# A change to a kernel

A Trainium2 kernel in Tile. Each change is traced through the code before it is run; then its result is given, and at the end why.

## The reference

~~~python
import math
import jax, jax.numpy as jnp
from jax import lax
import numpy as np
D_MODEL = 2048
BATCH = 1
SEQ = 512
DEPTH = 1
SGU_WIDTH = D_MODEL // 2
SGU_CHUNK = 128
SGU_GROUPS = 8
SGU_GROUP_DIM = SGU_WIDTH // SGU_GROUPS
HY_WIDTH = D_MODEL // 2
HY_ORDER = 2
HY_SHORT = 3
HY_EMB = 33
HY_BANDS = (HY_EMB - 1) // 2
HY_FILTER_HIDDEN = 64
HY_DIRS = 2
HY_DECAY_TARGET = 1e-2
HY_FAST_DECAY = 0.3
HY_SLOW_DECAY = 1.5
HY_FILTER_INIT_SCALE = 0.05
N_BRANCHES = 2
D_FF = 4 * D_MODEL
IN_WIDTH = 2 * SGU_WIDTH + (HY_ORDER + 1) * HY_WIDTH + N_BRANCHES * D_MODEL
N_MOD = 6
DEEPNORM_ALPHA = (2.0 * DEPTH) ** 0.25
DEEPNORM_BETA = (8.0 * DEPTH) ** -0.25
LN_EPS = 1e-5
kernel_name = "hybrid_gmlp_hyena_deepnorm_adaln_block"
def layer_norm(x, g, b):
    xf = x.astype(jnp.float32)
    mu = jnp.mean(xf, axis=-1, keepdims=True)
    var = jnp.mean(jnp.square(xf - mu), axis=-1, keepdims=True)
    y = (xf - mu) * lax.rsqrt(var + LN_EPS) * g.astype(jnp.float32) + b.astype(jnp.float32)
    return y.astype(x.dtype)
def spatial_gating(u, v, ln_g, ln_b, w_s, b_s):
    bsz, s, _ = v.shape
    n_chunks = s // SGU_CHUNK
    vn = layer_norm(v, ln_g, ln_b).reshape(bsz, n_chunks, SGU_CHUNK, SGU_GROUPS, SGU_GROUP_DIM)
    mixed = jnp.einsum('gqp,bnpgc->bnqgc', w_s, vn) + b_s.T[None, None, :, :, None]
    return u * mixed.reshape(bsz, s, SGU_WIDTH)
def short_conv(z, w, b):
    s = z.shape[1]
    pad = HY_SHORT // 2
    zp = jnp.pad(z, ((0, 0), (pad, HY_SHORT - 1 - pad), (0, 0)))
    return sum(w[j] * zp[:, j:j + s] for j in range(HY_SHORT)) + b
def hyena_filters(L, w1, b1, w2, b2, freq, w3):
    f32 = jnp.float32
    t = jnp.linspace(0.0, 1.0, L, dtype=f32)[:, None]
    omega = 2.0 * math.pi * jnp.arange(L, dtype=f32)[:, None] / L
    bands = jnp.linspace(1e-4, HY_BANDS - 1, HY_BANDS, dtype=f32)[None, :]
    feats = jnp.concatenate([t, jnp.cos(bands * omega), -jnp.sin(bands * omega)], axis=-1)
    fr = freq.astype(f32)
    h = jnp.sin(fr * (feats @ w1.astype(f32) + b1.astype(f32)))
    h = jnp.sin(fr * (h @ w2.astype(f32) + b2.astype(f32)))
    h = h @ w3.astype(f32)
    min_decay = math.log(HY_DECAY_TARGET) / HY_SLOW_DECAY
    max_decay = math.log(HY_DECAY_TARGET) / HY_FAST_DECAY
    deltas = jnp.abs(jnp.linspace(min_decay, max_decay, HY_WIDTH, dtype=f32))
    window = jnp.exp(-t * deltas)
    return h.reshape(L, HY_DIRS, HY_ORDER, HY_WIDTH) * window[:, None, None, :]
def two_sided_spectrum(h_fwd, h_bwd):
    L, ch = h_fwd.shape
    k = jnp.concatenate([h_fwd.at[0].add(h_bwd[0]), jnp.zeros((1, ch), h_fwd.dtype), h_bwd[:0:-1]], axis=0)
    return jnp.fft.rfft(k, axis=0)
def fft_long_conv(u, k_spec, skip):
    L = u.shape[1]
    uf = u.astype(jnp.float32)
    y = jnp.fft.irfft(jnp.fft.rfft(uf, n=2 * L, axis=1) * k_spec[None], n=2 * L, axis=1)[:, :L]
    return (y + uf * skip.astype(jnp.float32)).astype(u.dtype)
def hyena(z, conv_w, conv_b, w1, b1, w2, b2, freq, w3, skip):
    z = short_conv(z, conv_w, conv_b)
    v, x1, x2 = jnp.split(z, HY_ORDER + 1, axis=-1)
    filt = hyena_filters(z.shape[1], w1, b1, w2, b2, freq, w3)
    y = v
    for n, gate in enumerate((x1, x2)):
        k_spec = two_sided_spectrum(filt[:, 0, n], filt[:, 1, n])
        y = gate * fft_long_conv(y, k_spec, skip[n])
    return y
def setup_inputs(seed: int = 0) -> dict:
    key = jax.random.key(seed)
    keys = iter(jax.random.split(key, 40))
    D = D_MODEL
    L = DEPTH
    def nrm(shape, scale):
        return jax.random.normal(next(keys), shape, jnp.float32) * scale
    return {
        "x": nrm((BATCH, SEQ, D), 1.0),
        "c": nrm((BATCH, D), 1.0),
        "w_ada": nrm((L, D, N_MOD * D), 0.5 * D ** -0.5),
        "b_ada": nrm((L, N_MOD * D), 0.02),
        "w_in": nrm((L, D, IN_WIDTH), D ** -0.5),
        "b_in": nrm((L, IN_WIDTH), 0.02),
        "sgu_ln_g": 1.0 + nrm((L, SGU_WIDTH), 0.05),
        "sgu_ln_b": nrm((L, SGU_WIDTH), 0.02),
        "sgu_w": nrm((L, SGU_GROUPS, SGU_CHUNK, SGU_CHUNK), SGU_CHUNK ** -0.5),
        "sgu_b": 1.0 + nrm((L, SGU_GROUPS, SGU_CHUNK), 0.1),
        "hy_conv_w": nrm((L, HY_SHORT, (HY_ORDER + 1) * HY_WIDTH), HY_SHORT ** -0.5),
        "hy_conv_b": nrm((L, (HY_ORDER + 1) * HY_WIDTH), 0.02),
        "hy_w1": nrm((L, HY_EMB, HY_FILTER_HIDDEN), HY_EMB ** -0.5),
        "hy_b1": nrm((L, HY_FILTER_HIDDEN), 0.1),
        "hy_w2": nrm((L, HY_FILTER_HIDDEN, HY_FILTER_HIDDEN), HY_FILTER_HIDDEN ** -0.5),
        "hy_b2": nrm((L, HY_FILTER_HIDDEN), 0.1),
        "hy_freq": 1.0 + nrm((L, HY_FILTER_HIDDEN), 0.1),
        "hy_w3": nrm((L, HY_FILTER_HIDDEN, HY_DIRS * HY_ORDER * HY_WIDTH), HY_FILTER_INIT_SCALE * HY_FILTER_HIDDEN ** -0.5),
        "hy_skip": nrm((L, HY_ORDER, HY_WIDTH), 0.5),
        "w_branch_a": nrm((L, SGU_WIDTH, D), DEEPNORM_BETA * SGU_WIDTH ** -0.5),
        "w_branch_b": nrm((L, HY_WIDTH, D), DEEPNORM_BETA * HY_WIDTH ** -0.5),
        "w_o": nrm((L, D, D), DEEPNORM_BETA * D ** -0.5),
        "b_o": nrm((L, D), 0.02),
        "ln1_g": 1.0 + nrm((L, D), 0.05),
        "ln1_b": nrm((L, D), 0.02),
        "w_m1": nrm((L, D, D_FF), DEEPNORM_BETA * D ** -0.5),
        "b_m1": nrm((L, D_FF), 0.02),
        "w_m2": nrm((L, D_FF, D), DEEPNORM_BETA * D_FF ** -0.5),
        "b_m2": nrm((L, D), 0.02),
        "ln2_g": 1.0 + nrm((L, D), 0.05),
        "ln2_b": nrm((L, D), 0.02),
    }
def reference(x, c, w_ada, b_ada, w_in, b_in, sgu_ln_g, sgu_ln_b, sgu_w, sgu_b,
              hy_conv_w, hy_conv_b, hy_w1, hy_b1, hy_w2, hy_b2, hy_freq, hy_w3, hy_skip,
              w_branch_a, w_branch_b, w_o, b_o, ln1_g, ln1_b,
              w_m1, b_m1, w_m2, b_m2, ln2_g, ln2_b):
    split_pts = [SGU_WIDTH, 2 * SGU_WIDTH, 2 * SGU_WIDTH + (HY_ORDER + 1) * HY_WIDTH]
    cond = jax.nn.silu(c)
    for l in range(DEPTH):
        mod = (cond @ w_ada[l] + b_ada[l])[:, None, :]
        sh1, sc1, g1, sh2, sc2, g2 = jnp.split(mod, N_MOD, axis=-1)
        h = x * (1.0 + sc1) + sh1
        z = h @ w_in[l] + b_in[l]
        z_u, z_v, z_h, z_g = jnp.split(z, split_pts, axis=-1)
        y_a = spatial_gating(jax.nn.gelu(z_u, approximate=False), jax.nn.gelu(z_v, approximate=False),
                             sgu_ln_g[l], sgu_ln_b[l], sgu_w[l], sgu_b[l]) @ w_branch_a[l]
        y_b = hyena(z_h, hy_conv_w[l], hy_conv_b[l], hy_w1[l], hy_b1[l], hy_w2[l], hy_b2[l],
                    hy_freq[l], hy_w3[l], hy_skip[l]) @ w_branch_b[l]
        gate_a, gate_b = jnp.split(jax.nn.sigmoid(z_g), N_BRANCHES, axis=-1)
        mix = (gate_a * y_a + gate_b * y_b) @ w_o[l] + b_o[l]
        x = layer_norm(DEEPNORM_ALPHA * x + g1 * mix, ln1_g[l], ln1_b[l])
        h = x * (1.0 + sc2) + sh2
        f = jnp.square(jax.nn.relu(h @ w_m1[l] + b_m1[l])) @ w_m2[l] + b_m2[l]
        x = layer_norm(DEEPNORM_ALPHA * x + g2 * f, ln2_g[l], ln2_b[l])
    return x
_drawn_inputs = setup_inputs
def setup_inputs(seed=0):
    import zlib
    import numpy as np
    out = dict(_drawn_inputs(seed))
    spreads = {}
    factors = {'b_ada': 7.731,
     'b_in': 8.0,
     'sgu_ln_g': 64.0,
     'sgu_ln_b': 200.0,
     'sgu_b': 64.0,
     'hy_conv_w': 2.674,
     'hy_conv_b': 8.0,
     'hy_w1': 4.505,
     'hy_b1': 8.0,
     'hy_w2': 3.888,
     'hy_b2': 8.0,
     'hy_freq': 8.0,
     'hy_w3': 3.717,
     'hy_skip': 2.926,
     'b_o': 45.618,
     'ln1_b': 2.839,
     'b_m1': 8.0,
     'b_m2': 8.0,
     'ln2_b': 2.772}
    for name, (base, spread) in spreads.items():
        noise = np.random.default_rng([zlib.crc32(name.encode()), seed]).standard_normal(out[name].shape)
        drawn = base * np.exp(spread * noise) if base else spread * noise
        out[name] = __import__('jax').numpy.asarray(drawn.astype(out[name].dtype))
    for name, factor in factors.items():
        out[name] = (out[name] * factor).astype(out[name].dtype)
    return out
~~~

## The kernel

This version passes the check below. Parts that the changes do not touch are left out, as marked.

~~~python
import math
from contextlib import ExitStack
import numpy as np
import concourse.bass as bass
import concourse.tile as tile
from concourse import mybir
from concourse._compat import with_exitstack
from concourse.masks import make_identity
F32 = mybir.dt.float32
F32R = mybir.dt.float32r
AF = mybir.ActivationFunctionType
OP = mybir.AluOpType
PSUM = bass.MemoryType.PSUM
DRAM = bass.MemoryType.DRAM
P = 128
D = 2048
L = 512
KC = D // P
W = 1024
FF = 8192
SLAB = 8
NSLAB = FF // (SLAB * P)
HID = 64
EMB = 33
# ... lines 25 to 33 left out
def block_kernel(ctx: ExitStack, tc: tile.TileContext, t):
    nc = tc.nc
    const = ctx.enter_context(tc.tile_pool(name="const", bufs=1))
    heap = ctx.enter_context(tc.tile_pool(name="heap", bufs=39))
    actp = ctx.enter_context(tc.tile_pool(name="actp", bufs=KC))
    wts = ctx.enter_context(tc.tile_pool(name="wts", bufs=3))
    small = ctx.enter_context(tc.tile_pool(name="small", bufs=2))
    dram = ctx.enter_context(tc.tile_pool(name="dram", bufs=1, space=DRAM))
    psum = ctx.enter_context(tc.tile_pool(name="psum", bufs=8, space=PSUM))
    ALL = slice(0, L)
    HALVES = slice(0, L // 2), slice(L // 2, L)
    def slot(name, dt=F32):
        return heap.tile([P, 512], dt, name=name, tag="slot")
    def slot_pair(name):
        return slot(name + "h", F32R), slot(name + "l", F32R)
    def act_pair(kc):
        both = actp.tile([P, 1024], F32R, name=f"act{kc}", tag="act")
        return both[:, 0:512], both[:, 512:1024]
    def bank(name):
        return psum.tile([P, 512], F32, name=name, tag="bank")
    def f32(ap):
        return ap.bitcast(F32)
    def load(dst, src):
        nc.sync.dma_start(dst, src)
        return dst
# ... lines 59 to 90 stand in the diff
            if w is None:
                self.done = True
                return
            raw = wts.tile([P, 1024], F32, name="wraw", tag="wraw")
            load(raw, w[cg, kp])
            self.raw.append((raw, (w.name, cg, kp)))
        def take(self, w, cg, kp):
            while self.raw and len(self.ready) <= self.ahead:
                raw, what = self.raw.pop(0)
                hi = wts.tile([P, 1024], F32R, name="whi", tag="whi")
                lo = wts.tile([P, 1024], F32R, name="wlo", tag="wlo")
                split(raw, hi, lo)
                self.ready.append((hi, lo, what))
                self.load()
            hi, lo, what = self.ready.pop(0)
            assert what == (w.name, cg, kp), (what, w.name, cg, kp)
            return hi, lo
    weights = Weights()
    background = []
    def dense_steps(out, w, cg, pairs, act, tok=ALL, by_token=False, stages=None, tail=False):
        n = tok.stop - tok.start
        full = [bank(f"d{i}") for i in range(4)]
        out.extend(b[:, :n] for b in full)
        def products(i, kp, hi, lo):
            for j in range(2):
                kc = 2 * kp + j
                ah, al = act[kc]
                first, last = kc == 0, kc == 2 * pairs - 1
# ... lines 119 to 129 left out
        kept = []
        for kp in range(pairs):
# ... lines 132 to 151 left out
    def dense(*args, **kw):
        out = []
        for _ in dense_steps(out, *args, **kw):
            pass
        return out
# ... lines 157 to 166 left out
    def cload(name, shape):
        return load(const.tile(list(shape), F32, name="c_" + name), t[name])
    hw1 = cload("hw1", (EMB, HID))
    featT = load(slot("featT")[:EMB], t["featT"])
    hcol = cload("hcol", (HID, 3))
    hw2 = cload("hw2", (HID, HID))
    bada = cload("bada", (P, 6, KC))
    cond = const.tile([P, D], F32, name="cond")
    for h in range(4):
        c_ = slice(512 * h, 512 * (h + 1))
# ... lines 177 to 179 left out
    inv_d = const.tile([P, 1], F32, name="inv_d")
    nc.vector.memset(inv_d, 1.0 / D)
    mean4 = const.tile([P, P], F32, name="mean4")
    nc.vector.memset(mean4, 1.0 / 512.0)
    dots = const.tile([P, 6, KC, 2], F32, name="dots")
    mod = const.tile([P, 6, KC], F32, name="mod")
    class Modulation:
        def __init__(self, order, room=lambda: 0):
            self.order, self.raw, self.room = [(m, kc, h) for m, kc in order for h in range(2)], [], room
        def load(self):
            early = sum(r[0] for r in self.raw)
            more = early < min(self.room(), 8)
            if self.order and (more or len(self.raw) - early < 3):
                m, kc, h = self.order.pop(0)
                if more:
                    raw = actp.tile([P, 1024], F32, name="araw", tag="act")
                else:
                    raw = wts.tile([P, 1024], F32, name="araw", tag="araw")
                load(raw, t["ada"][m, kc, h])
                self.raw.append((more, raw, m, kc, h))
        def step(self):
            _, raw, m, kc, h = self.raw.pop(0)
            nc.vector.scalar_tensor_tensor(raw, raw, 1.0, cond[:, 1024 * h:1024 * (h + 1)], op0=OP.mult,
                                           op1=OP.mult, accum_out=dots[:, m, kc, h:h + 1])
            if len(self.raw) < 8:
                self.load()
# ... lines 206 to 212 stand in the diff
        def __init__(self, w, x, hid, out):
            self.out = out[:HID]
            ps = bank("flt")
            nc.tensor.matmul(ps[:HID], w, x, start=True, stop=True)
            nc.scalar.activation(self.out, ps[:HID], AF.Identity, bias=hfb[:, hid:hid + 1], scale=hcol[:, 2:3])
        def finish(self):
            s, k, x = self.out, slot("sine_k")[:HID], slot("sine_x")[:HID]
            nc.vector.tensor_scalar(k, s, 1.0 / TWO_PI, MAGIC, op0=OP.mult, op1=OP.add)
            for c in (C1, C2, C3):
                nc.vector.tensor_scalar(x, k, -MAGIC, -c, op0=OP.add, op1=OP.mult)
                nc.vector.tensor_tensor(s, s, x, op=OP.add)
            nc.vector.tensor_scalar(s, s, math.pi, -math.pi, op0=OP.min, op1=OP.max)
            nc.scalar.activation(s, s, AF.Sin)
            return s
    def table(name, tiles):
        out = [load(slot(name), t[name][i]) for i in range(tiles)]
        def columns(k):
            return out[k // 4][:, k % 4 * P:(k % 4 + 1) * P]
        return columns
    class Forward:
        def __init__(self, src, cs):
            self.src, self.cs = src, cs
        def minus(self, out, a, b):
            if self.cs:
                nc.vector.scalar_tensor_tensor(out, a, -1.0, b, op0=OP.mult, op1=OP.add)
            else:
                nc.vector.tensor_tensor(out, a, b, op=OP.subtract)
        def even(self):
            ee = bank("f_ee")
            nc.tensor.matmul(ee, fc(4 * self.cs), self.src[0], start=True, stop=True)
            self.e0, self.ea = slot("bf_e0"), slot("bf_ea")
            nc.scalar.copy(self.e0, ee)
            self.eo = bank("f_eo")
            nc.tensor.matmul(self.eo, fc(4 * self.cs + 1), self.src[2], start=True, stop=True)
        def odd(self):
            self.o = []
            for cols in ((2, 3), (6, 8)) if self.cs == 0 else ((6, 7), (2, 9)):
                o = bank("f_o")
                for i, k in enumerate(cols):
                    nc.tensor.matmul(o, fc(k), self.src[2 * i + 1], start=(i == 0), stop=(i == 1))
                self.o.append(o)
        def sums(self, tiles):
            nc.vector.tensor_tensor(self.ea, self.e0, self.eo, op=OP.add)
            self.minus(self.e0, self.e0, self.eo)
            for half, e in enumerate((self.ea, self.e0)):
                o = self.o[half]
                nc.vector.tensor_tensor(tiles[half], e, o, op=OP.add)
                self.minus(tiles[2 + half], e, o)
# ... lines 261 to 315 stand in the diff
        hi, lo = act_pair(kc)
        sc, sh = mod[:, 1, kc:kc + 1], mod[:, 0, kc:kc + 1]
        nc.scalar.activation(hi, xt, AF.Identity, bias=sh, scale=sc)
# ... lines 319 to 383 stand in the diff
            n = 8 * which + 4 * hf + i
            z, y = slot("hz"), slot("hy")
            nc.scalar.activation(z, ps[i], AF.Identity, bias=bin_c[:, 16 + n:17 + n], scale=1.0)
            nc.scalar.activation(y, ps[i], AF.Identity, bias=cb[:, n:n + 1], scale=hcw[:, n, 1:2])
            nc.vector.scalar_tensor_tensor(y[:, 1:], z[:, :L - 1], hcw[:, n, 0:1], y[:, 1:],
                                           op0=OP.mult, op1=OP.add)
            nc.vector.scalar_tensor_tensor(y[:, :L - 1], z[:, 1:], hcw[:, n, 2:3], y[:, :L - 1],
# ... lines 391 to 396 stand in the diff
            nc.tensor.transpose(ps[:, i * P:(i + 1) * P], src[i].rearrange("c (p k) -> c k p", k=4)[:, cl, :], ident)
        x = slot("tok")
        nc.scalar.copy(x, ps)
        dst.append(x)
    class Conv:
        def __init__(self, o, hf):
            self.o, self.hf, self.u, self.c, self.s, self.k = o, hf, [], [], [], []
        def odd(self):
            self.fw = [Forward(self.u, cs) for cs in range(2)]
            got = []
            for cs in range(2):
                one, three, x, y = bank("f_1"), bank("f_3"), slot("odd"), slot("odd")
                nc.tensor.matmul(three, fc(4 * cs + 3), self.u[3], start=True, stop=True)
                nc.scalar.copy(x, three)
                nc.tensor.matmul(one, fc(4 * cs + 2), self.u[1], start=True, stop=True)
                nc.vector.tensor_tensor(y, one, x, op=OP.add)
                nc.vector.tensor_tensor(x, one, x, op=OP.subtract)
                got.append((y, x))
            (ca, sb), (sa, cb) = got
            self.fw[0].o, self.fw[1].o = (ca, cb), (sa, sb)
        def even(self, cs):
            fw, out = self.fw[cs], (self.c, self.s)[cs]
            fw.even()
# ... lines 420 to 427 stand in the diff
            ck, sk = self.k[i]
            c_, s_, x = self.c[i], self.s[i], slot("prod")
            nc.vector.tensor_tensor(x, s_, sk, op=OP.mult)
            nc.vector.tensor_tensor(sk, c_, sk, op=OP.mult)
            nc.vector.tensor_tensor(c_, c_, ck, op=OP.mult)
            nc.vector.tensor_tensor(s_, s_, ck, op=OP.mult)
            nc.vector.tensor_tensor(c_, c_, x, op=OP.subtract)
            nc.vector.tensor_tensor(s_, s_, sk, op=OP.add)
        def fold(self, part):
            def both(a, b):
                s = slot("sum")
                nc.vector.tensor_tensor(s, a, b, op=OP.add)
                nc.vector.tensor_tensor(a, a, b, op=OP.subtract)
                return s, a
            if part < 2:
                x = (self.c, self.s)[part]
                a, am = both(x[0], x[2])
                b, bm = both(x[1], x[3])
            if part == 0:
                self.ce, self.co = both(a, b)
                self.ca, self.cb = am, bm
            elif part == 1:
                self.so, self.se = both(am, bm)
                self.sa, self.sb = a, b
            else:
                x1, x3 = both(self.ca, self.sb)
                y1, y3 = both(self.sa, self.cb)
                self.y = (self.ce, self.se), (x1, y1), (self.co, self.so), (x3, y3)
    COLUMN = 0, 2, 1, 3
    def inverse(y, cl, gate, dst):
        ps = bank("inv")
        for cs in range(2):
            nc.tensor.matmul(ps, ic(4 * cs + COLUMN[cl]), y[cl][cs], start=(cs == 0), stop=(cs == 1))
# ... lines 461 to 472 stand in the diff
        bh, bl = slot_pair("B")
        split(gate, bh, bl)
        Bp.append((bh, bl))
    def do(f, *args):
        return lambda: f(*args)
    c1, c2 = [Conv(0, hf) for hf in range(2)], [Conv(1, hf) for hf in range(2)]
    xg = [], []
    def into(conv, src):
        return {1: [do(to_tokens, src, cl, conv.u) for cl in range(2)],
                2: [do(to_tokens, src, cl, conv.u) for cl in range(2, 4)],
                3: [do(conv.odd)], 4: [do(conv.even, 0), do(conv.fetch, 0)], 5: [do(conv.even, 1), do(conv.fetch, 1)],
                6: [do(conv.times, 0), do(conv.fetch, 2)], 7: [do(conv.times, 1), do(conv.fetch, 3)]}
    def between(conv):
        return {0: [do(conv.times, 2)], 1: [do(conv.times, 3)], 2: [do(conv.fold, 0)], 3: [do(conv.fold, 1)],
                4: [do(conv.fold, 2)]}
    def out_of(conv, gate, dst, after):
        return {1: [do(to_tokens, gate, cl, dst) for cl in range(2)],
                2: [do(to_tokens, gate, cl, dst) for cl in range(2, 4)],
                3: [lambda: [inverse(conv.y, cl, dst[cl], got) for cl in (0, 2)]],
                4: [lambda: [inverse(conv.y, cl, dst[cl], got) for cl in (1, 3)], lambda: after.u.extend(dst)],
                6: [do(after.odd)], 7: [do(after.even, 0)]}
    def merged(*parts):
        out = {}
        for p_ in parts:
            for k, v in p_.items():
# ... lines 498 to 523 stand in the diff
        for i in range(4):
            n = 40 + 16 * branch + 4 * cg + i
            s_ = slot("sg")
# ... lines 527 to 535 stand in the diff
            mix.append(sg[i])
    zv = [[None, None] for _ in range(4)]
    mv = const.tile([P, 4, 2], F32, name="mv")
    st = const.tile([P, 4, 2, 6], F32, name="st")
    for hf in range(2):
        bb = load(slot("bvb"), t["b_v"][hf:hf + 1].broadcast_to([P, 512]))
        ps = dense(t["w_in"], 2 + hf, 8, h1, by_token=True)
        for i in range(4):
            zv[i][hf] = slot(f"zv{i}{hf}")
            nc.vector.tensor_tensor(zv[i][hf], ps[i], bb, op=OP.add)
        for i in range(4):
            nc.scalar.activation(zv[i][hf], zv[i][hf], AF.Gelu)
        for i in range(4):
            nc.vector.bn_stats(st[:, i, hf], zv[i][hf])
    def normed():
        for i in range(4):
            nc.vector.bn_aggr(mv[:, i], st[:, i])
        return rstd_of(mv[:, :, 1])
    def norm_rows(hf):
        return [load(slot("sln"), t[n][hf:hf + 1].broadcast_to([P, 512])) for n in ("sgu_g", "sgu_lb")]
    def norm(hf, i):
        (lg, lb), z = ln_rows[hf], zv[i][hf]
        nc.vector.tensor_scalar(z, z, mv[:, i, 0:1], rv[:, i:i + 1], op0=OP.subtract, op1=OP.mult)
        nc.vector.tensor_tensor(z, z, lg, op=OP.mult)
        nc.vector.tensor_tensor(z, z, lb, op=OP.add)
    def rows(hf):
# ... lines 562 to 565 left out
        ps = bank("mix")
# ... lines 567 to 573 left out
    mixed = [], []
# ... lines 575 to 577 left out
    stages = {1 + i: [do(norm, 0, i)] for i in range(4)}
    stages.update({5: [do(norm, 1, 0)], 6: [do(norm, 1, 1), do(rows, 0)], 7: [do(norm, 1, 2), do(norm, 1, 3)]})
    sg = gate(0, 0, stages)
    for hf in range(2):
        stages = {k: [do(spatial, k // 3, i, mixed[k // 3]) for i in (2 * (k % 3) - 2, 2 * (k % 3) - 1)]
# ... lines 583 to 585 left out
        ps = dense(t["w_in"], hf, 8, h1, stages=stages)
# ... lines 587 to 598 left out
    for cg in range(4):
        if cg:
            sg = gate(0, cg)
        ps = dense(t["w_a"], cg, 4, Ap,
                   stages={k: [do(parts, 3 * k + j) for j in range(3)] for k in range(4)} if cg == 3 else None)
# ... lines 604 to 610 left out
    for kc in range(12, KC):
        parts(kc)
    class Norm:
# ... lines 614 to 616 left out
        def first(self, chunks):
# ... lines 618 to 626 left out
        def add(self, chunks, fresh=False, tok=ALL):
# ... lines 628 to 638 left out
        def sums(self, tok):
            ps = bank("ln_ps")
            for k, acc in enumerate((self.s, self.s2)):
                for i in range(2):
                    c0 = tok.start + i * P
                    nc.tensor.matmul(ps[:, 2 * k + i:2 * k + i + 1], acc[:, c0:c0 + P], inv_d, start=True, stop=True)
            m = small.tile([P, 4], F32, name="ln_m", tag="ln_m")
            nc.vector.tensor_copy(m, ps[:, 0:4])
            v = small.tile([P, 2], F32, name="ln_v", tag="ln_v")
            nc.vector.tensor_mul(v, m[:, 0:2], m[:, 0:2])
            nc.vector.tensor_tensor(v, m[:, 2:4], v, op=OP.subtract)
            nc.vector.tensor_scalar(v, v, 0.0, None, op0=OP.max)
            r = rstd_of(v)
            nc.vector.scalar_tensor_tensor(m[:, 0:2], m[:, 0:2], -1.0, r, op0=OP.mult, op1=OP.mult)
            self.cols = r, m
# ... lines 654 to 672 left out
    gbo, a2, s2, ag, ab = (lnc[:, i] for i in range(5))
# ... lines 674 to 687 left out
    def add_to(ln, ps, gate_, cg, count, tok=ALL):
# ... lines 689 to 717 left out
    for cg in range(4):
        stages = {2: [do(residual, 4 * cg + i) for i in range(4)]}
# ... lines 720 to 735 left out
    def hidden(ps, n0, f, tok=ALL):
# ... lines 737 to 757 left out
    w1, w2 = t["w_m1"], t["w_m2"]
    n1 = SLAB // 4
    for s in range(NSLAB):
        f = []
        for cg in range(n1):
# ... lines 763 to 768 left out
            else:
                stages = {k: [do(skip_path, 2 * k + j) for j in range(2)] for k in range(8)} if n0 == 4 else None
# ... lines 771 to 776 left out
        for cg in range(3):
            stages = {}
            if cg == 1:
                stages = {2: [do(first_group, ln2)], 3: [(lambda n=n: ln2.shifted(r1[n])) for n in range(4, 8)]}
            if cg == 2:
                stages = {k: [(lambda n=n: ln2.shifted(r1[n])) for n in range(8 + 2 * k, 10 + 2 * k)] for k in range(4)}
            add_to(ln2, dense(w2, 4 * s + cg, SLAB // 2, f, stages=stages), g2, cg, cg > 0)
        add_to(ln2, dense(w2, 4 * s + 3, SLAB // 2, f, HALVES[0], tail=True), g2, 3, True, HALVES[0])
        ps = dense(w2, 4 * s + 3, SLAB // 2, f, HALVES[1], tail=True,
                   stages={1: [do(ln2.sums, HALVES[0])], "tail": [do(ln2.spread, HALVES[0])] + [
# ... lines 787 to 798 left out
def _transforms():
# ... lines 800 to 803 left out
    fwd = np.zeros((3, 128, 512), np.float32)
# ... lines 805 to 809 left out
    return fwd, inv
def _features():
# ... lines 812 to 815 left out
    arg = (bands * omega).astype(f)
    feats = np.concatenate([tt, np.cos(arg), -np.sin(arg)], axis=-1).astype(f)
    lo, hi = math.log(1e-2) / 1.5, math.log(1e-2) / 0.3
    deltas = np.abs(np.linspace(lo, hi, W)).astype(f)[None, :]
    win = np.exp((-tt * deltas).astype(f)).astype(f)
    return np.ascontiguousarray(feats.T), win
def _blocks(w, pairs_last=True):
    k, n = w.shape
    a = w.reshape(k // 256, 2, 128, n // 512, 512).transpose(3, 0, 2, 1, 4)
    return np.ascontiguousarray(a).reshape(n // 512, k // 256, 128, 1024)
def _layout(x, c, w_ada, b_ada, w_in, b_in, sgu_ln_g, sgu_ln_b, sgu_w, sgu_b,
            hy_conv_w, hy_conv_b, hy_w1, hy_b1, hy_w2, hy_b2, hy_freq, hy_w3, hy_skip,
            w_branch_a, w_branch_b, w_o, b_o, ln1_g, ln1_b,
            w_m1, b_m1, w_m2, b_m2, ln2_g, ln2_b):
    con = np.ascontiguousarray
    col = lambda v: con(v.reshape(-1, 128).T)
    feats, win = _features()
    fwd, inv = _transforms()
# ... lines 834 to 840 stand in the diff
    a["skip"] = con(hy_skip[0].reshape(2, 2, 512))
    a["xT"] = con(x[0].T).reshape(KC, 128, L)
    a["ada"] = con(w_ada[0].T.reshape(6, KC, 128, 2, 1024).transpose(0, 1, 3, 2, 4))
    a["bada"] = con(b_ada[0].reshape(6, KC, 128).transpose(2, 0, 1))
    a["w_in"] = _blocks(w_in[0])
    a["bin"] = col(b_in[0])
    a["b_v"] = con(b_in[0][W:2 * W]).reshape(2, 512)
    cw = np.concatenate([hy_conv_w[0], hy_conv_b[0][None]], axis=0)
    a["hcw"] = con(cw.reshape(4, 24, 128).transpose(2, 1, 0))
    a["sgu_g"], a["sgu_lb"] = con(sgu_ln_g[0]).reshape(2, 512), con(sgu_ln_b[0]).reshape(2, 512)
    a["sgu_w"] = con(sgu_w[0].reshape(2, 4, 128, 128).transpose(0, 3, 1, 2)).reshape(2, 128, 512)
    a["sgu_b"] = con(sgu_b[0]).reshape(2, 512)
    a["w_a"], a["w_b"], a["w_o"] = _blocks(w_branch_a[0]), _blocks(w_branch_b[0]), _blocks(w_o[0])
    vecs = np.stack([b_o[0], ln1_g[0], ln1_b[0], b_m2[0], ln2_g[0], ln2_b[0]])
    a["cols"] = con(vecs.reshape(6, KC, 128).transpose(2, 0, 1))
    a["w_m1"], a["bm1"] = _blocks(w_m1[0]), col(b_m1[0])
    m2 = w_m2[0].reshape(NSLAB, SLAB // 2, 2, 128, 4, 512).transpose(0, 4, 1, 3, 2, 5)
    a["w_m2"] = con(m2).reshape(NSLAB * 4, SLAB // 2, 128, 1024)
# ... lines 859 to 874 left out
~~~

## The check

Each version is built for the chip and then run in the instruction-level simulator with its race detector on. The run must end, and the outputs must be finite and agree with the reference within bounds. A version can fail by a data race, a semaphore race, a deadlock, NaN or inf, wrong values, a read of memory that it has not written, or a refusal by the build. The simulator fills memory that was never written with NaN and refuses most reads of bytes that still belong to an earlier tile. Tile gives a tile its slot at its first write; tiles of one tag take their slots in the order in which the code first writes them, while other ready work may be reordered; a deadlock over slots is found when the kernel is built. The race detector takes semaphore waits and drains, with what follows from them, as order. Queue order serves between TensorE's matmuls and transposes, except in the row-tile case below; on another engine it does not order a compute instruction's write after an earlier compute instruction's read, whatever the distance. It also counts as data races, when nothing orders them, two engines on one PSUM bank and 32-partition quadrant, reads included; two matmuls from different row tiles of one tiling mode into one bank and quadrant; and two Pool instructions in which different Q7 cores both read or both write the same 16 partitions, the cores being counted from each operand's start partition. A wait on an engine's compute instruction covers its earlier compute instructions. Most reads of SBUF or PSUM bytes last written under another tensor's name are refused, padding included.

## Change 1, to the kernel above

~~~diff
--- before.py
+++ after.py
@@ -59,32 +59,40 @@
     def split(src, hi, lo):
         nc.scalar.copy(hi, src)
         nc.vector.tensor_tensor(lo, src, f32(hi), op=OP.subtract)
-    def groups():
-        w_in = t["w_in"]
-        for cg in range(4, 10):
-            yield w_in, cg, 8
-        for cg in range(4):
-            yield w_in, 14 + cg, 8
-            yield t["w_b"], cg, 4
-        for cg in (2, 3, 10, 0, 1):
-            yield w_in, cg, 8
-        for cg in range(4):
-            yield t["w_a"], cg, 4
-            if cg < 3:
-                yield w_in, 11 + cg, 8
-        for cg in (0, 1, 2, 3, 3):
-            yield t["w_o"], cg, 8
-        for s in range(NSLAB):
-            n = SLAB // 4
-            if s == 0:
-                yield t["w_m1"], 0, 8
-            for cg in range(n):
-                yield t["w_m1"], s * n + cg, 8
-            for cg in (0, 1, 2, 3) if s < NSLAB - 1 else (0, 1, 2, 3, 3):
-                yield t["w_m2"], s * 4 + cg, SLAB // 2
+    def blocks():
+        w_in, w_o, w1, w2 = t["w_in"], t["w_o"], t["w_m1"], t["w_m2"]
+        for kp in range(8):
+            for cg in (4, 5):
+                yield w_in, cg, kp
+        def groups():
+            for cg in (6, 7, 8, 9, 14):
+                yield w_in, cg
+            for cg in range(4):
+                if cg < 3:
+                    yield w_in, 15 + cg
+                yield t["w_b"], cg
+            for cg in (2, 3, 10, 0, 1):
+                yield w_in, cg
+            for cg in range(4):
+                yield t["w_a"], cg
+                if cg < 3:
+                    yield w_in, 11 + cg
+            for cg in (0, 1, 2, 3, 3):
+                yield w_o, cg
+            for s in range(NSLAB):
+                n = SLAB // 4
+                if s == 0:
+                    yield w1, 0
+                for cg in range(n):
+                    yield w1, s * n + cg
+                for cg in (0, 1, 2, 3) if s < NSLAB - 1 else (0, 1, 2, 3, 3):
+                    yield w2, s * 4 + cg
+        for w, cg in groups():
+            for kp in range(w.shape[1]):
+                yield w, cg, kp
     class Weights:
         def __init__(self):
-            self.blocks = ((w, cg, kp) for w, cg, n in groups() for kp in range(n))
+            self.blocks = blocks()
             self.raw, self.ready, self.ahead, self.done = [], [], 1, False
         def load(self):
             w, cg, kp = next(self.blocks, (None, 0, 0))
@@ -206,7 +214,7 @@
     def mod_sum(m, kc):
         nc.vector.tensor_tensor(mod[:, m, kc], dots[:, m, kc, 0], dots[:, m, kc, 1], op=OP.add)
         nc.vector.tensor_tensor(mod[:, m, kc], mod[:, m, kc], bada[:, m, kc], op=OP.add)
-    spec = dram.tile([2, 4, 2, P, 512], F32, name="spec")
+    spec = dram.tile([2, 2, 4, 2, P, 512], F32, name="spec")
     hfb = const.tile([HID, 2], F32, name="hfb")
     nc.vector.tensor_scalar(hfb, hcol[:, 0:2], hcol[:, 2:3], None, op0=OP.mult)
     class Sine:
@@ -261,55 +269,62 @@
     PARTS = [(o, hf, cs) for o, hf in ((1, 1), (1, 0), (0, 0), (0, 1)) for cs in range(2)]
     class Filters:
         def __init__(self):
-            self.one = Sine(hw1, featT, 0, slot("sine")).finish()
+            self.one = Sine(hw1, featT, 0, slot("sine"))
             self.a2 = slot("sine")
             nc.gpsimd.memset(self.a2[HID:], 0.0)
             nc.gpsimd.memset(self.a2[HID:HID + 1, 0:1], 1.0)
-            self.stores, self.kept = [], {}
+            self.src, self.stores, self.kept, self.win = [], [], {}, []
         def middle(self):
-            self.two = Sine(hw2, self.one, 1, self.a2)
+            self.two = Sine(hw2, self.one.finish(), 1, self.a2)
         def ready(self):
             self.two.finish()
             self.a2 = self.a2.rearrange("h (p k) -> h k p", k=4)
         def fetch(self, n):
             o, hf, cs = PARTS[n]
             if cs == 0:
-                self.w = [slot("w3") for _ in range(2)]
+                w = [slot("w3") for _ in range(2)]
                 for d in range(2):
-                    load(self.w[d][:HID], t["w3"][o, hf, d])
-                self.sum = slot("w3p")
-                load(self.sum[HID:HID + 1], t["skip"][o, hf:hf + 1])
-            if n in (0, 2, 6):
-                self.win = [load(slot("win"), t["win"][hf, cl]) for cl in range(4)]
-        def taps(self, n):
-            cs = n % 2
-            if cs == 0:
+                    load(w[d][:HID], t["w3"][o, hf, d])
+                both = slot("w3p")
+                load(both[HID:HID + 1], t["skip"][o, hf:hf + 1])
+                self.raw = w, both
+            if n == 0:
+                for i in (2, 3, 0, 1):
+                    self.win.append(load(actp.tile([P, 1024], F32, name="win", tag="act"), t["win"][i]))
+        def mixed(self, n):
+            if n % 2 == 0:
+                self.w, self.sum = self.raw
                 wf, wb = (w[:HID] for w in self.w)
                 nc.gpsimd.tensor_tensor(self.sum[:HID], wf, wb, op=OP.add)
                 nc.gpsimd.tensor_tensor(wf, wf, wb, op=OP.subtract)
+        def taps(self, n):
+            hf, cs = PARTS[n][1:]
             k, w = (HID, self.w[0]) if cs else (HID + 1, self.sum)
-            self.src = []
+            src = []
             for cl in range(4):
                 ps = bank("flt")
                 nc.tensor.matmul(ps, self.a2[:k, cl, :], w[:k], start=True, stop=True)
                 x = slot("flt")
                 nc.scalar.copy(x, ps)
-                nc.gpsimd.tensor_tensor(x, x, self.win[cl], op=OP.mult)
-                self.src.append(x)
+                win = self.win[2 * (1 - hf) + cl // 2][:, cl % 2 * 512:(cl % 2 + 1) * 512]
+                nc.gpsimd.tensor_tensor(x, x, win, op=OP.mult)
+                src.append(x)
+            self.src.append(src)
+        def store(self):
             for dst, x in self.stores:
                 nc.sync.dma_start(dst, x)
             self.stores = []
-        def transform(self, n, tiles=()):
+        def transform(self, n):
             o, hf, cs = PARTS[n]
-            sp = list(tiles) or [slot("spec") for _ in range(4)]
-            if o:
-                self.stores = [(spec[hf, i, cs], sp[i]) for i in range(4)]
+            sp = [slot("spec") for _ in range(4)]
+            if o or hf:
+                self.stores.extend((spec[o, hf, i, cs], sp[i]) for i in range(4))
             else:
                 self.kept[hf, cs] = sp
-            fw = Forward(self.src, cs)
+            fw = Forward(self.src.pop(0), cs)
             fw.even()
             fw.odd()
-            return lambda: fw.sums(sp)
+            fw.sums(sp)
     h1 = []
     def first_input(kc, xt):
         mod_sum(slice(0, 2), kc)
@@ -319,65 +334,6 @@
         nc.scalar.activation(xt, xt, AF.Identity, bias=sh, scale=sc)
         nc.gpsimd.tensor_tensor(lo, xt, f32(hi), op=OP.subtract)
         h1.append((hi, lo))
-    flt = Filters()
-    for h in range(4):
-        c_ = cond[:, 512 * h:512 * (h + 1)]
-        s_ = slot("silu")
-        nc.scalar.activation(s_, c_, AF.Sigmoid)
-        nc.vector.tensor_tensor(c_, c_, s_, op=OP.mult)
-    for m in (1, 4):
-        nc.vector.tensor_scalar(bada[:, m], bada[:, m], 1.0, None, op0=OP.add)
-    ada = Modulation(((m, kc) for kc in range(KC) for m in range(2)), lambda: KC - 2 - len(h1))
-    for _ in range(4):
-        ada.load()
-    def x_chunk(kc):
-        return load(slot("xT"), t["xT"][kc]) if kc < KC else None
-    xt = [x_chunk(0)]
-    flt.middle()
-    for _ in range(4):
-        ada.step()
-    xt.append(x_chunk(1))
-    for _ in range(4):
-        ada.load()
-    flt.fetch(0)
-    first_input(0, xt[0])
-    flt.ready()
-    weights.load()
-    ps_v = []
-    group = dense_steps(ps_v, t["w_in"], 4, 8, h1)
-    fw = None
-    for m in range(KC // 2):
-        kc = 2 * m + 1
-        xt.append(x_chunk(kc + 1))
-        for _ in range(4):
-            ada.step()
-        first_input(kc, xt[kc])
-        xt.append(x_chunk(kc + 2))
-        if m == 0:
-            weights.load()
-            weights.load()
-        next(group)
-        if fw is not None:
-            fw()
-        flt.taps(m)
-        if m < KC // 2 - 1:
-            flt.fetch(m + 1)
-        if m == 0:
-            fc = table("fwd", 3)
-        if m < KC // 2 - 1:
-            for _ in range(4):
-                ada.step()
-            first_input(kc + 1, xt[kc + 1])
-            fw = flt.transform(m)
-        if m == 1:
-            bin_c = cload("bin", (P, 72))
-            hcw = cload("hcw", (P, 24, 4))
-            cb = const.tile([P, 24], F32, name="cb")
-        if m == 4:
-            nc.vector.tensor_tensor(cb, hcw[:, :, 1], bin_c[:, 16:40], op=OP.mult)
-            nc.vector.tensor_tensor(cb, cb, hcw[:, :, 3], op=OP.add)
-    weights.ahead = 2
-    next(group, None)
     def short_conv(ps, which, hf):
         out = []
         for i in range(4):
@@ -391,6 +347,68 @@
                                            op0=OP.mult, op1=OP.add)
             out.append(y)
         return out
+    flt = Filters()
+    silu = [slot("silu") for _ in range(4)]
+    quarters = [cond[:, 512 * h:512 * (h + 1)] for h in range(4)]
+    for s_, c_ in zip(silu, quarters):
+        nc.scalar.activation(s_, c_, AF.Sigmoid)
+    ada = Modulation(((m, kc) for kc in range(KC) for m in range(2)), lambda: KC - 2 - len(h1) - len(flt.win))
+    for _ in range(3):
+        ada.load()
+    flt.fetch(0)
+    flt.middle()
+    for s_, c_ in zip(silu, quarters):
+        nc.vector.tensor_tensor(c_, c_, s_, op=OP.mult)
+    for m in (1, 4):
+        nc.vector.tensor_scalar(bada[:, m], bada[:, m], 1.0, None, op0=OP.add)
+    flt.ready()
+    xt = []
+    def x_load():
+        if len(xt) < KC:
+            xt.append(load(slot("xT"), t["xT"][len(xt)]))
+    def x_chunk():
+        x_load()
+        for _ in range(4):
+            ada.step()
+        first_input(len(h1), xt[len(h1)])
+    x_load()
+    fc = table("fwd", 3)
+    for _ in range(5):
+        ada.load()
+    flt.mixed(0)
+    flt.taps(0)
+    for n in range(8):
+        if n < 6:
+            flt.fetch(n + 2)
+        if n < 7:
+            flt.mixed(n + 1)
+            flt.taps(n + 1)
+        x_chunk()
+        if n < 7:
+            flt.store()
+        flt.transform(n)
+        if n >= 5:
+            weights.load()
+    flt.win = []
+    ps_v = [], []
+    two = [dense_steps(ps, t["w_in"], 4 + i, 8, h1) for i, ps in enumerate(ps_v)]
+    yv = []
+    for kp in range(8):
+        x_chunk()
+        for i, group in enumerate(two):
+            next(group)
+            if kp == 7:
+                next(group, None)
+                yv.append(short_conv(ps_v[i], 0, i))
+        if kp == 1:
+            bin_c = cload("bin", (P, 72))
+            hcw = cload("hcw", (P, 24, 4))
+            cb = const.tile([P, 24], F32, name="cb")
+        if kp == 4:
+            nc.vector.tensor_tensor(cb, hcw[:, :, 1], bin_c[:, 16:40], op=OP.mult)
+            nc.vector.tensor_tensor(cb, cb, hcw[:, :, 3], op=OP.add)
+    flt.store()
+    weights.ahead = 2
     def to_tokens(src, cl, dst):
         ps = bank("tr")
         for i in range(4):
@@ -420,8 +438,8 @@
             out.extend([slot("fw"), slot("fw"), *fw.o])
             fw.sums(out)
         def fetch(self, i):
-            if self.o:
-                self.k.append([load(slot("spec"), spec[self.hf, i, cs]) for cs in range(2)])
+            if self.o or self.hf:
+                self.k.append([load(slot("spec"), spec[self.o, self.hf, i, cs]) for cs in range(2)])
             else:
                 self.k.append([flt.kept[self.hf, cs][i] for cs in range(2)])
         def times(self, i):
@@ -461,12 +479,12 @@
         nc.vector.tensor_tensor(gate, ps, gate, op=OP.mult)
         dst.append(gate)
     Bp = []
-    def inverse_T(y, i, gate):
+    def inverse_T(conv, i, gate):
         s = slice(i * P, (i + 1) * P)
         ps = bank("inv2")
         for cl in range(4):
             for cs in range(2):
-                nc.tensor.matmul(ps[:, cl * P:(cl + 1) * P], y[cl][cs][:, s], ic(4 * cs + COLUMN[cl]),
+                nc.tensor.matmul(ps[:, cl * P:(cl + 1) * P], conv.y[cl][cs][:, s], ic(4 * cs + COLUMN[cl]),
                                  start=(cs == 0), stop=(cs == 1))
         g = gate.rearrange("c (p k) -> c p k", k=4)
         nc.vector.tensor_tensor(g, ps.rearrange("c (k p) -> c p k", k=4), g, op=OP.mult)
@@ -498,26 +516,19 @@
                 out.setdefault(k, []).extend(v)
         return out
     got = []
-    yv0 = short_conv(ps_v, 0, 0)
-    def last_filter():
-        pairs = [wts.tile([P, 1024], F32, name="spec", tag="araw") for _ in range(2)]
-        flt.transform(7, [x[:, 512 * i:512 * (i + 1)] for x in pairs for i in range(2)])()
-    yv1 = short_conv(dense(t["w_in"], 5, 8, h1, stages=merged({0: [last_filter]}, into(c1[0], yv0))), 0, 1)
-    yx0 = short_conv(dense(t["w_in"], 6, 8, h1, stages=merged(between(c1[0]), into(c1[1], yv1))), 1, 0)
+    yx0 = short_conv(dense(t["w_in"], 6, 8, h1, stages=into(c1[0], yv[0])), 1, 0)
+    yx1 = short_conv(dense(t["w_in"], 7, 8, h1, stages=merged(between(c1[0]), into(c1[1], yv[1]))), 1, 1)
     ic = table("inv", 2)
-    yx1 = short_conv(dense(t["w_in"], 7, 8, h1, stages=merged(
-        between(c1[1]), out_of(c1[0], yx0, xg[0], c2[0]))), 1, 1)
     def last(conv):
         return {1: [do(conv.even, 1), do(conv.fetch, 0)], 2: [do(conv.times, 0), do(conv.fetch, 1)],
                 3: [do(conv.times, 1), do(conv.fetch, 2)], 4: [do(conv.times, 2), do(conv.fetch, 3)],
                 5: [do(conv.times, 3)], 6: [do(conv.fold, 0)], 7: [do(conv.fold, 1), do(conv.fold, 2)]}
-    x20 = short_conv(dense(t["w_in"], 8, 8, h1, stages=merged(last(c2[0]), out_of(c1[1], yx1, xg[1], c2[1]))), 2, 0)
-    x21 = short_conv(dense(t["w_in"], 9, 8, h1, stages=merged(
-        last(c2[1]), {2 + i: [(lambda i=i: inverse_T(c2[0].y, i, x20[i]))] for i in range(4)})), 2, 1)
+    def back(conv, gates, first):
+        return {first + i: [do(inverse_T, conv, i, gates[i])] for i in range(4)}
+    x20 = short_conv(dense(t["w_in"], 8, 8, h1, stages=merged(
+        between(c1[1]), out_of(c1[0], yx0, xg[0], c2[0]))), 2, 0)
+    x21 = short_conv(dense(t["w_in"], 9, 8, h1, stages=merged(last(c2[0]), out_of(c1[1], yx1, xg[1], c2[1]))), 2, 1)
     ada = Modulation((m, kc) for m in (2, 4, 3, 5) for kc in range(KC))
-    for _ in range(3):
-        ada.load()
-    background.extend([ada.step] * 128)
     def gate(branch, cg, stages=None):
         ps = dense(t["w_in"], 10 + 4 * branch + cg, 8, h1, stages=stages)
         out = []
@@ -527,9 +538,15 @@
             nc.scalar.activation(s_, ps[i], AF.Sigmoid, bias=bin_c[:, n:n + 1], scale=1.0)
             out.append(s_)
         return out
+    gates = [gate(1, 0, merged(last(c2[1]), back(c2[0], x20, 2)))]
+    for _ in range(3):
+        ada.load()
+    background.extend([ada.step] * 96 + [lambda: (ada.step(), ada.step())] * 16)
     mix = []
     for cg in range(4):
-        sg = gate(1, cg, {2 + i: [(lambda i=i: inverse_T(c2[1].y, i, x21[i]))] for i in range(4)} if cg == 0 else None)
+        if cg < 3:
+            gates.append(gate(1, cg + 1, back(c2[1], x21, 1) if cg == 0 else None))
+        sg = gates.pop(0)
         ps = dense(t["w_b"], cg, 4, Bp)
         for i in range(4):
             nc.vector.tensor_tensor(sg[i], sg[i], ps[i], op=OP.mult)
@@ -834,7 +851,7 @@
     a = {}
     a["c"] = con(c)
     a["featT"], a["fwd"], a["inv"] = feats, fwd, inv
-    a["win"] = con(win.reshape(128, 4, 2, 512).transpose(2, 1, 0, 3))
+    a["win"] = con(win.reshape(128, 2, 2, 2, 512).transpose(3, 1, 0, 2, 4)).reshape(4, 128, 1024)
     a["hw1"], a["hw2"] = con(hy_w1[0]), con(hy_w2[0])
     a["hcol"] = con(np.stack([hy_b1[0], hy_b2[0], hy_freq[0]], axis=1))
     a["w3"] = con(hy_w3[0].reshape(HID, 2, 2, 2, 512).transpose(2, 3, 1, 0, 4))
~~~

### Trace

1. The diff, hunk by hunk.
- `groups()` becomes `blocks()`: groups 4 and 5 of `w_in` interleave by `kp`; later order changes; tags `wraw`, `whi`, `wlo`.
- `spec` in DRAM grows to `[2, 2, 4, 2, P, 512]`, indexed by `o` first.
- `Filters`: `finish()` of the first sine moves to `middle`; `fetch` stores `self.raw`; new `mixed` and `store`; `self.src` becomes a queue; `win` is four `[P, 1024]` tiles of tag `act`; `transform` calls `sums` itself.
- The old prologue loop is removed.
- New prologue: eight filter trips, then eight trips of two dense groups (8 `bank` tiles); `cb`, `bin_c`, `hcw`.
- `Conv.fetch` reads `spec[o, hf, i, cs]` when `o or hf`.
- `inverse_T` takes `conv` and reads `conv.y` late.
- Stage schedules shift by one group; `last_filter` goes; `ic` moves.
- `gates` queue; `background` becomes 96 single and 16 double steps.
- `_layout`: `win` becomes `(4, 128, 1024)`.

2. Weight order. Calls in the new code: (4,kp),(5,kp) for kp 0..7, then 6, 7, 8, 9, then `gate(1, 0)` = 10+4+0 = 14. The loop gives 15, `w_b` 0, 16, `w_b` 1, 17, `w_b` 2, `w_b` 3. `blocks()` yields the same list. `w.shape[1]` is `k // 256`: 8 for `w_in`, `w_o`, `w_m1`, 4 for `w_a`, `w_b`, and `SLAB // 2` = 4 for `w_m2`. These equal the old pair counts, so the `assert` in `take` holds as far as the printed calls go.

3. Window layout. `win.reshape(128, 2, 2, 2, 512)` has axes (p, k//2, k%2, hf, c); the transpose gives (hf, k//2, p, k%2, c), so tile index is 2·hf + cl//2. The load order `(2, 3, 0, 1)` puts hf=1 at list places 0, 1 and hf=0 at 2, 3. `self.win[2 * (1 - hf) + cl // 2]` with hf=1, cl=3 is place 1, columns 512:1024, which is correct; hf=0, cl=0 is place 2, tile 0. This index closes.

4. Which fetch feeds which `taps`? `PARTS` is 0:(1,1,0), 1:(1,1,1), 2:(1,0,0), 3:(1,0,1), 4:(0,0,0), 5:(0,0,1), 6:(0,1,0), 7:(0,1,1). `self.raw` is replaced only when `cs == 0`, and `mixed(n)` takes it only when `n % 2 == 0`.
- Before the loop: `fetch(0)`, `mixed(0)`, `taps(0)` use the weights of (1,1).
- n=0: `fetch(2)` sets `raw` to (1,0); `mixed(1)` does nothing; `taps(1)` uses `self.w[0]`, still (1,1) as wf−wb. Correct.
- n=1: `fetch(3)` has cs=1 and does nothing; `mixed(2)` takes (1,0); `taps(2)`.
- n=2: `fetch(4)`; `taps(3)` on (1,0). n=3: `mixed(4)`.
- n=4: `fetch(6)`; n=5: `mixed(6)`, `taps(6)`; n=6: `taps(7)`.
- `self.src` holds two entries at each `transform(n)`, whose `pop(0)` returns part n; at n=7 one entry is left and popped.
No part meets another part's weights. Rows 0..64 of `both` are written (row 64 by the `skip` load, rows 0..63 by `mixed`) before the matmul over `k = HID + 1`.

5. `spec` writers and readers. `transform` queues stores for parts 0–3, 6, 7 and keeps 4, 5 as `kept[0, cs]`. `store()` at n=1..6 flushes parts 0..3; n=7 skips it, so `extend` holds parts 6 and 7 until the `flt.store()` after the dense loop. The first read of `spec[0, 1]` is `c1[1].fetch` in group 7, traced later than that store. `c2[0]`, `c2[1]` read `spec[1, 0]`, `spec[1, 1]`, written by parts 2, 3 and 0, 1. `c1[0]` reads `kept`. `spec` is a pool tile, so Tile puts the DMA wait; the Trainium skill, "DMA: Bandwidth & Descriptors", states that a shared queue alone would not order the read.

6. PSUM in the second loop. `two` holds 4+4 tiles of tag `bank` with `bufs=8`, exactly the pool. Does anything else ask for a bank inside? `x_chunk` runs `ada.step` and `first_input`, neither calls `bank`. All filter banks are read by `transform(7)` before. At kp=7 `short_conv` evacuates each group. Each accumulator owns its bank, so the two open groups do not clear each other's bits. Lines 119–151 of `dense_steps` are left out. Group kp needs `h1[2kp+1]`: at kp=0 nine chunks exist, at kp=7 sixteen. `cb` is written at kp=4, read at kp=7.

7. Tag `act`, 16 slots, now shared by `h1`, `win`, early `araw`. `more = early < min(room, 8)` with `room = 14 − len(h1) − len(win)`.
- Three early loads, then four `win`, then five early: 12 slots.
- Chunk 0: room 10, early stays 8; with `h1` 1 the total is 13.
- Chunk 2: room 8; 8+4+3 = 15.
- Chunk 3: room 7, a pop leaves 7, `7 < 7` fails, so one fewer; 7+4+4 = 15.
- Chunk 7: room 3; at most 3+4+8 = 15.
- After `flt.win = []`: chunk 8 has room 6; 6+9 = 15, and the `win` tiles were last read in `taps(7)`.
The total stays under 16. The `araw` fallback is limited by `len(self.raw) - early < 3` against `bufs=3`. 64 loads meet 16×4 steps, and `raw` refills while `order` lasts.

8. Tag `slot`, 39 slots. Filter peak, n=6: `a2` 1, `fwd` 3, w3 3, `src` 8, `kept` 8, part 6 spectra 4, `e0`/`ea` 2, `xT` 1–2: about 31. In the dense loop: `fwd` 3, `kept` 8, pending stores 8, then `yv` 8 plus `z`: under 30. The pending stores are issued after `short_conv`, which fits without their slots.
- Group 7: `fwd` 3, `c1[0]` spectra 8, kept halves 2, 3 (4), `yx0` 4, `yv[1]` 4, `c1[1]` tokens 4, then 8 spectra and 4 fetched as the tokens free: about 33–36.
- Group 8: `fwd` 3, `inv` 2, `c1[0].y` 8, `yx0` 4, `yx1` 4, `c1[1]` 8, its k 4, gate tokens 4 at stage 2 after k frees: about 35.
- Group 9 end: tables 5, `x20` 4, `c2[0].y` 8, `c2[1].c` and odd parts 6, `x21` 4+z: about 29.
- Gate 14: `inv` 2, `fwd` 3, `x21` 4, `c2[1]` 8, k 4, `c2[0].y` 8, `x20` turning into `Bp` 8: 37 at most, with `prod` 38.
The margin is thin but not crossed. In `fold(2)` the `both` calls add two `sum` slots after the k tiles are gone.

9. Stage order and late names. `out_of(c1[0])` in group 8 reads `conv.y`, set by `fold(2)` in group 7. `c1[1].y` is set at stage 4 of group 8, read in group 9. `back(c2[0], x20, 2)` reads `c2[0].y` from stage 7 of group 9. `back(c2[1], x21, 1)` runs in group 15, after `last(c2[1])` in group 14, so `Bp` has 8 pairs before `dense(t["w_b"], 0, 4, Bp)`. `ic` is defined before group 8. Banks with stages: 4 accumulators plus short-lived ones such as `eo`, `ee` or `one`, `three`.

10. `background`: 96 + 2×16 = 128 steps, equal to 4×16×2 loads; the three first loads precede them. The line that pops it, and the first reads of `mod[:, 2]`, are left out. From group 15 to the end of `w_a` the block count is 24+16+40+16+24 = 120, enough for 112 entries at one per block.

11. Operands. The new Pool multiply reads SBUF only, `x` and `win` both from partition 0, fp32. `weights.load()` runs at n=5, 6, 7, filling the three `wraw` slots before the first `take`. No SBUF pool size changes, so SBUF use is the same.

12. Weighing. No certain fault was found. The possible ones are a slot deadlock on the heap around gate 14 (count 37–38 of 39) and a late `ada` step read too early in unprinted lines. The riskiest new access is the read of `spec[0, 1, i, cs]`, closed by the `flt.store()` before `weights.ahead = 2`. The forecast is a pass, with a build-time deadlock as the next likeliest result.

Verdict before the run: it passes the check (chance of passing: 66 in 100).

### Result

The version passed the check.

## Why change 1 passed

A near version gave wrong values:

~~~text
output 0 (1, 512, 2048): relative error 9.131e-01 (under 2e-2 is asked for); farthest at (0, 468, 1706): -10.129254341125488 for 0.3908592164516449
~~~

From that version to this one:

~~~diff
--- before.py
+++ after.py
@@ -274,5 +274,5 @@
             nc.gpsimd.memset(self.a2[HID:], 0.0)
             nc.gpsimd.memset(self.a2[HID:HID + 1, 0:1], 1.0)
-            self.stores, self.kept, self.win = [], {}, []
+            self.src, self.stores, self.kept, self.win = [], [], {}, []
         def middle(self):
             self.two = Sine(hw2, self.one.finish(), 1, self.a2)
@@ -301,5 +301,5 @@
             hf, cs = PARTS[n][1:]
             k, w = (HID, self.w[0]) if cs else (HID + 1, self.sum)
-            self.src = []
+            src = []
             for cl in range(4):
                 ps = bank("flt")
@@ -309,5 +309,6 @@
                 win = self.win[2 * (1 - hf) + cl // 2][:, cl % 2 * 512:(cl % 2 + 1) * 512]
                 nc.gpsimd.tensor_tensor(x, x, win, op=OP.mult)
-                self.src.append(x)
+                src.append(x)
+            self.src.append(src)
         def store(self):
             for dst, x in self.stores:
@@ -321,5 +322,5 @@
             else:
                 self.kept[hf, cs] = sp
-            fw = Forward(self.src, cs)
+            fw = Forward(self.src.pop(0), cs)
             fw.even()
             fw.odd()
~~~

The new prologue traces `flt.taps(n + 1)` before `flt.transform(n)` in the same trip, so two sets of windowed taps are live. The rule comes from the code: `transform(n)` must read the four tiles that `taps(n)` made, because `PARTS[n]` fixes `cs` and the destination, `spec[o, hf, i, cs]` or `kept`. `self.src.append(src)` and `Forward(self.src.pop(0), cs)` keep this pairing: the queue holds parts n and n+1 for n = 0 to 6, and part 7 alone at n = 7.

The near version kept `self.src = []` inside `taps` and `Forward(self.src, cs)`. That served the old loop, where `taps(m)` and `transform(m)` shared one index. Under the new order `taps(n + 1)` replaces the list first. Parts 0 to 6 get the taps of the next part: the difference filter under `cs` 0, and the sum filter of another `(o, hf)` under `cs` 1. Only part 7 is right, so all four filters are wrong. Every tile read was written, so the output is finite and wrong, which fits "relative error 9.131e-01". The message names no tensor inside the kernel; the tie rests on these being the only lines that differ. A chip run: not run.

The trace in hindsight. Step 4 decided it: it ran `pop(0)` against `PARTS` and found each part paired with its own taps. Step 12 named the `spec[0, 1, i, cs]` read as riskiest; the near version broke at the `self.src` queue. Step 7 is false in "The total stays under 16": after chunk 15 `h1` alone holds 16 `act` tiles, equal to `bufs=KC`, which still fits. Step 8 rested on estimated slot counts; steps 6 and 10 rested on left-out lines of `dense_steps` and the `background` pop. The result settles both open doubts of step 12: the build found no deadlock over slots, and `mod` was right when read in the simulator.

To carry over. When a loop is re-pipelined so that the producer of trip n+1 is traced before the consumer of trip n, check every Python attribute that hands tiles between them: run the trips by hand and confirm that the consumer gets its own trip's tiles.
